# Two-layer hybrid trunk: convolution, state-space, attention and mixture-of-experts feed-forward

A Trainium2 kernel in raw Bass, and a series of changes to it. Each change is traced through the code, then its result is given.

The kernel runs one instruction stream per engine, and counting semaphores alone order those streams. Weights stream into slots of `ring` that `PLAN` assigns, while GpSimd multiplies and folds the later `ada_w` chunks into `aacc`. For each layer the tensor engine fills PSUM banks of `ps` with norm sums, projections, attention scores, state-space products and output pairs. The scalar engine applies activations and evacuates the projections, and the vector engine does the normalizations, convolutions, merges and residuals. A dense feed-forward block follows layer 0's mixing part, a routed loop over eight experts follows layer 1's, and a final norm ends the kernel.

## The inputs

The reference program's inputs, by name, type and shape:

~~~text
x: float32 [1, 256, 1024]
c: float32 [1, 1024]
norm1_w: float32 [2, 1024]
norm2_w: float32 [2, 1024]
ada_w: float32 [2, 1024, 6144]
ada_b: float32 [2, 6144]
w_in: float32 [2, 1024, 8208]
conf_conv_w: float32 [2, 31, 512]
conf_conv_b: float32 [2, 512]
conf_ln_w: float32 [2, 512]
conf_ln_b: float32 [2, 512]
conf_out: float32 [2, 512, 1024]
ssm_conv_w: float32 [2, 4, 1536]
ssm_conv_b: float32 [2, 1536]
ssm_dt_bias: float32 [2, 16]
ssm_A_log: float32 [2, 16]
ssm_D: float32 [2, 16]
ssm_norm_w: float32 [2, 1024]
ssm_out: float32 [2, 1024, 1024]
attn_out: float32 [2, 512, 1024]
mix_out: float32 [2, 1024, 1024]
ffn_w_gate: float32 [1, 1024, 2816]
ffn_w_up: float32 [1, 1024, 2816]
ffn_w_down: float32 [1, 2816, 1024]
moe_router_w: float32 [1, 1024, 8]
moe_router_b: float32 [1, 8]
moe_w_gate: float32 [1, 8, 1024, 3584]
moe_w_up: float32 [1, 8, 1024, 3584]
moe_w_down: float32 [1, 8, 3584, 1024]
final_norm_w: float32 [1024]
~~~

## The kernel

This version passes the check below. Parts that the changes do not touch are left out, as marked.

~~~python
import concourse.bass as bass
from concourse import mybir
from contextlib import ExitStack
P = 128
D_MODEL, SEQ, DEPTH = 1024, 256, 2
KT = D_MODEL // P
TT = SEQ // P
CONF_WIDTH, CONF_TAPS = 512, 31
CT = CONF_WIDTH // P
HEADS_S, GROUPS = 16, 2
DI = 1024
XT = 12
SSM_TAPS = 4
HEADS_A, DH = 8, 64
IN_WIDTH = 8208
DT_COL = 3584
FFN_DENSE, FFN_EXPERT, EXPERTS = 2816, 3584, 8
EPS = 1e-6
NEG = -1e30
PADC = CONF_TAPS - 1
VAL, GLU, Z, XBC, Q, K, V, GATE = 0, 4, 8, 16, 28, 32, 36, 40
W_CHUNKS = 32
LOOPED = 12
ADA_CHUNKS = 24
ADA_FIRST = 8
SLOTS = 6
ADA_SLOTS = 2
HALF = 64
SIZES = (HALF, 128, 160, 192, 256)
GD, GE = FFN_DENSE // 256, FFN_EXPERT // 256
R_N1, R_N2, R_ADA, R_CB, R_LW, R_LB, R_SB, R_SN, R_FN = 0, 8, 16, 64, 68, 72, 76, 88, 96
ROWS = 104
# ... lines 33 to 52 left out
def trunk(nc, x, c, norm1_w, norm2_w, ada_w, ada_b, w_in, conf_conv_w, conf_conv_b, conf_ln_w, conf_ln_b, conf_out,
# ... lines 54 to 57 left out
    ALU, ACT, AX = mybir.AluOpType, mybir.ActivationFunctionType, mybir.AxisListType
    ds = bass.ds
    ORDER, PLAN, LAST, FILLS = ring_plan()
    moe_w_gate, moe_w_up, moe_w_down = moe_w_gate[0], moe_w_up[0], moe_w_down[0]
    ctx = ExitStack()
    with ctx:
        def sb(name, shape, dt=fp32):
            return ctx.enter_context(nc.sbuf_tensor(name, shape, dt))
        def sem(name):
            return ctx.enter_context(nc.semaphore(name))
# ... lines 68 to 107 left out
        ps = ctx.enter_context(nc.psum_tensor("ps", [P, 8, 512], fp32))
# ... lines 109 to 269 left out
        def slot_of(key):
            s, n, _ = PLAN[key]
            return s, 16 * n
        def wide(s):
            return ring[:, s, :].rearrange("p (k n) -> p k n", k=8)
        def half(s):
            return ring[:, s, :].rearrange("p (k n) -> p k n", k=4)
        def rows2(s):
            return ring[:, s, :].rearrange("p (j n) -> p j n", j=2)
# ... lines 279 to 292 left out
            def columns(w, col, width):
                return w[:, col:col + width].rearrange("(k p) n -> p k n", p=P)
# ... lines 295 to 327 left out
            def expert_loads(e, g, b):
                sp.wait_ge(gu_s, e * (2 * GE) + g * 2 + 2 * GD - 2)
                col = g * 256
                sp.dma_start(wide(b), moe_w_gate[ds(e, 1)].rearrange("e (k p) n -> p (e k) n", p=P)[:, :, ds(col, 256)]
                             ).then_inc(full[b], 16)
                sp.dma_start(wide(2 + b), moe_w_up[ds(e, 1)].rearrange("e (k p) n -> p (e k) n", p=P)[:, :, ds(col, 256)]
                             ).then_inc(full[2 + b], 16)
            def expert_down(e, g, b):
                sp.wait_ge(dn_s, e * GE + g + DN0 + GD - 1)
                q = e * GE + g
                sp.dma_start(rows2(4 + b), moe_w_down.rearrange("e r n -> (e r) n")[ds(q * 256, 256), :]
                             .rearrange("(j p) n -> p j n", p=P)).then_inc(full[4 + b], 16)
# ... lines 340 to 346 left out
                        expert_down(e, i * 2 + b - 1, 1 - b)
                expert_down(e, GE - 1, 1)
            for t in range(TT):
                sp.wait_ge(o_s, 2 * t + 2)
                sp.dma_start(out[0, t * P:(t + 1) * P, :], o_tm[:, t, :]).then_inc(od_s, 16)
            sp.wait_ge(od_s, 16 * TT)
        @block.gpsimd
        def _(pool):
            g = nc.gpsimd
            g.memset(ident[:, :], 0.0).then_inc(pcst, 1)
            pool.wait_ge(pcst, 1)
            g.affine_select(out=ident[:, :], in_=ident[:, :], compare_op=ALU.not_equal, fill=1.0, base=0,
                            pattern=[[-1, P]], channel_multiplier=1).then_inc(cst_s, 1)
            g.memset(ones[:, :], 1.0).then_inc(pcst, 1)
            g.memset(amask[:, :], 0.0).then_inc(pcst, 1)
            g.iota(slot_i[:, :], pattern=[[1, SEQ]], base=0, channel_multiplier=0).then_inc(pcst, 1)
            pool.wait_ge(pcst, 4)
            g.affine_select(out=triu[:, :], in_=ones[:, :], compare_op=ALU.is_ge, fill=0.0, base=0,
                            pattern=[[1, P]], channel_multiplier=-1).then_inc(cst_s, 1)
            g.affine_select(out=striu[:, :], in_=ones[:, :], compare_op=ALU.is_gt, fill=0.0, base=0,
                            pattern=[[1, P]], channel_multiplier=-1).then_inc(cst_s, 1)
            for c0 in (0, 256):
                g.affine_select(out=amask[:, c0:c0 + P], in_=amask[:, c0:c0 + P], compare_op=ALU.is_ge, fill=NEG,
                                base=0, pattern=[[-1, P]], channel_multiplier=1).then_inc(cst_s, 1)
            g.tensor_copy(slot_f[:, :], slot_i[:, :]).then_inc(cst_s, 1)
            g.memset(cpad[:, :, :], 0.0).then_inc(cst_s, 1)
            def ada_load(n):
                i = n - ADA_FIRST
                l, a, slot = n // ADA_CHUNKS, n % ADA_CHUNKS, (n + 1) % ADA_SLOTS
                if i < ADA_SLOTS:
                    pool.wait_ge(aacc_s, (2, ADA_FIRST)[i])
                else:
                    pool.wait_ge(apool_s, i - ADA_SLOTS + 1)
                g.dma_start(aring[:, slot, :].rearrange("p (k n) -> p k n", k=KT),
                            ada_w[l][:, 256 * a:256 * a + 256].rearrange("(k p) n -> p k n", p=P)
                            ).then_inc(afull[slot], 16)
            steps = 0
            for n in range(ADA_FIRST, ADA_FIRST + ADA_SLOTS):
                ada_load(n)
            pool.wait_ge(ccol_s, 1)
            for n in range(ADA_FIRST, DEPTH * ADA_CHUNKS):
                a, slot = n % ADA_CHUNKS, (n + 1) % ADA_SLOTS
                if n == ADA_CHUNKS:
                    pool.wait_ge(mg_s, 12)
                pool.wait_ge(afull[slot], 16 * ((n - ADA_FIRST) // ADA_SLOTS + 1))
                w = aring[:, slot, :].rearrange("p (k n) -> p k n", k=KT)
                last = g.tensor_tensor(w, w, ccol[:, :].unsqueeze(2).broadcast_to([P, KT, 256]), ALU.mult)
                for half_k in (4, 2, 1):
                    last.then_inc(pstep, 1)
                    steps += 1
                    pool.wait_ge(pstep, steps)
                    dst = w[:, 0:half_k, :] if half_k > 1 else aacc[:, a, :].unsqueeze(1)
                    last = g.tensor_tensor(dst, w[:, 0:half_k, :], w[:, half_k:2 * half_k, :], ALU.add)
                last.then_inc(apool_s, 1)
                if n + ADA_SLOTS < DEPTH * ADA_CHUNKS:
                    ada_load(n + ADA_SLOTS)
        CONSTS = 7
        def param_loads(layer):
            def rows(v):
                return v.rearrange("(m p) -> m p", p=P)
            for l in (layer,):
                for src, r in ((norm1_w[l], R_N1), (norm2_w[l], R_N2), (ada_b[l], R_ADA), (conf_conv_b[l], R_CB),
                               (conf_ln_w[l], R_LW), (conf_ln_b[l], R_LB), (ssm_conv_b[l], R_SB),
                               (ssm_norm_w[l], R_SN), (final_norm_w, R_FN)):
                    v = rows(src)
                    yield prow[r:r + v.shape[0], l, :], v
                yield cwrow[0:CONF_TAPS * CT, l, :], conf_conv_w[l].rearrange("k (m p) -> (k m) p", p=P)
                yield swrow[0:SSM_TAPS * XT, l, :], ssm_conv_w[l].rearrange("k (m p) -> (k m) p", p=P)
            for l in (layer,):
                yield wdt[:, l, :, :], w_in[l][:, DT_COL:DT_COL + HEADS_S].rearrange("(k p) n -> p k n", p=P)
                yield dtb[:, l, :], ssm_dt_bias[l:l + 1, :].broadcast_to([P, HEADS_S])
                yield alog[:, l, :], ssm_A_log[l:l + 1, :].broadcast_to([P, HEADS_S])
                yield dall[:, l, :], ssm_D[l:l + 1, :].broadcast_to([P, HEADS_S])
            if layer == 0:
                return
            yield rw[:, :, :], moe_router_w[0].rearrange("(k p) n -> p k n", p=P)
            yield rb[:, :], moe_router_b[0:1, :].broadcast_to([P, EXPERTS])
        N_PARAMS = [15, 15 + 2]
        @block.tensor
        def _(pe):
            mm = nc.tensor.matmul
            pe.wait_ge(cst_s, 1)
            pe.wait_ge(c_in_s, 16)
            nc.tensor.transpose(ps[:, 7, 0:KT], crow, ident[0:KT, 0:KT]).then_inc(ctr_s, 1)
            pe.wait_ge(x_in_s, 32)
            for m in range(KT):
                for t in range(TT):
                    last = nc.tensor.transpose(ps[:, m // 2, (m % 2) * SEQ + t * P:(m % 2) * SEQ + (t + 1) * P],
                                               x_in[:, t, m * P:(m + 1) * P], ident[:, :])
            last.then_inc(xtr_s, 1)
            pe.wait_ge(cst_s, CONSTS)
            def param_columns(l):
                pe.wait_ge(par_s[l], 16 * N_PARAMS[l])
                nc.tensor.transpose(ps[:, 5 + l, 0:ROWS], prow[0:ROWS, l, :], ident[0:ROWS, 0:ROWS])
                nc.tensor.transpose(ps[:, 5 + l, 128:128 + CONF_TAPS * CT], cwrow[0:CONF_TAPS * CT, l, :],
                                    ident[0:CONF_TAPS * CT, 0:CONF_TAPS * CT])
                nc.tensor.transpose(ps[:, 5 + l, 256:256 + SSM_TAPS * XT], swrow[0:SSM_TAPS * XT, l, :],
                                    ident[0:SSM_TAPS * XT, 0:SSM_TAPS * XT]).then_inc(prow_s, 1)
            def norm_sums(ni):
                pe.wait_ge(sq_s, ni + 1)
                for k in range(KT):
                    last = mm(ps[:, 2, 0:SEQ], ones[:, :], sq[:, k, :], start=(k == 0), stop=(k == KT - 1))
                last.then_inc(st_s, 1)
            def ada_transpose(l, q):
                n = ADA_CHUNKS // 2 * l + q
                if l == 0 and 2 * q < ADA_FIRST:
                    pe.wait_ge(aacc_s, 2 * q + 2)
                else:
                    pe.wait_ge(apool_s, ADA_CHUNKS * l + 2 * q + 2 - ADA_FIRST)
                if n >= 2:
                    pe.wait_ge(ared_s, n - 1)
                for j in range(4):
                    last = nc.tensor.transpose(ps[:, 3 + q % 2, j * P:(j + 1) * P],
                                               aacc[:, 2 * q + j // 2, (j % 2) * P:(j % 2 + 1) * P], ident[:, :])
                last.then_inc(atr_s, 1)
            def w_chunk(l, n, s, fill):
                pe.wait_ge(full[s], fill)
                for j in range(2):
                    for k in range(KT):
                        last = mm(ps[:, n % 2, j * SEQ:(j + 1) * SEQ], wide(s)[:, k, j * P:(j + 1) * P], hT[:, k, :],
                                  start=(k == 0), stop=(k == KT - 1))
                last.then_inc(proj_s, 1)
            def scores(l, h):
                if h >= 2:
                    pe.wait_ge(msk_s, HEADS_A * l + h - 1)
                p0 = DH * (h % 2)
                q, k = proj[p0:p0 + DH, Q + h // 2, :], proj[p0:p0 + DH, K + h // 2, :]
                mm(ps[:, 3 + h % 2, 0:P], q[:, 0:P], k[:, 0:P], start=True, stop=True)
                mm(ps[:, 3 + h % 2, P:P + SEQ], q[:, P:SEQ], k[:, :], start=True, stop=True).then_inc(sc_s, 1)
            def probs_transpose(l, h):
                pe.wait_ge(pr_s, HEADS_A * l + h + 1)
                for i in range(3):
                    last = nc.tensor.transpose(ps[:, 5 + h % 2, i * P:(i + 1) * P], sc[:, h % 2, (0, 1, 2)[i] * P:
                                               ((0, 1, 2)[i] + 1) * P], ident[:, :])
                last.then_inc(ptr_s, 1)
# ... lines 482 to 499 left out
            def y_batch(l, k):
# ... lines 501 to 512 left out
                last.then_inc(y_s, 1)
            def out_pair(l, idx, s, view, kk, cols, rhs):
                pair = 16 * l + idx
                if pair >= 2:
                    pe.wait_ge(mg_s, pair - 1)
                for j in range(2):
                    for k in range(kk):
                        last = mm(ps[:, idx % 2, j * SEQ:(j + 1) * SEQ], view(s)[:, k, (cols + j) * P:(cols + j + 1) * P],
                                  rhs[:, k, :], start=(k == 0), stop=(k == kk - 1))
                last.then_inc(om_s, 1)
            def gate_up(g_slot, u_slot, j, x_src, n, first=False):
                for w, c0 in ((g_slot, 0), (u_slot, SEQ)):
# ... lines 525 to 530 left out
            def down(slot, b, n, first, stop):
                for j in range(2):
                    for t in range((n + P - 1) // P):
                        rows = min(P, n - t * P)
                        for hf in range(2):
                            dst = ps[0:rows, 2 + 2 * t + hf, :] if rows > HALF else ps[HALF * hf:HALF * hf + rows, 4, :]
                            last = mm(dst, hm[:, b, j, t * P:t * P + rows],
                                      rows2(slot)[:, j, hf * 512:(hf + 1) * 512],
                                      start=(first and j == 0), stop=(stop and j == 1))
                last.then_inc(dn_s, 1)
            for l in range(DEPTH):
                norm_sums(2 * l)
                if l == 0:
                    param_columns(0)
                    for q in range(ADA_FIRST // 2):
                        ada_transpose(0, q)
                for t in range(TT):
                    for k in range(KT):
                        if t == 0:
                            pe.wait_ge(h_s, 2 * KT * l + k + 1)
                        last = mm(ps[:, 2, 256 + t * HEADS_S:256 + (t + 1) * HEADS_S], hT[:, k, t * P:(t + 1) * P],
                                  wdt[:, l, k, :], start=(k == 0), stop=(k == KT - 1))
                last.then_inc(dtmm_s, 1)
                with pe.Fori(0, LOOPED // SLOTS) as i:
                    for b in range(SLOTS):
                        s, f, _ = PLAN[("w", l, b)]
                        pe.wait_ge(ev_s, i * SLOTS + W_CHUNKS * l + b + 1)
                        w_chunk(l, b, s, i * 16 + 16 * f)
                def w_next(n):
                    pe.wait_ge(ev_s, W_CHUNKS * l + n + 1)
                    w_chunk(l, n, *slot_of(("w", l, n)))
                if l == 0:
                    param_columns(1)
                for n in range(LOOPED, 16):
                    w_next(n)
                pe.wait_ge(cv_s, CV0 + (l + 1) * CT * CONF_TAPS)
                for k in range(CT):
                    last = mm(ps[:, 2, 0:SEQ], ones[:, :], cacc[:, k, :], start=(k == 0), stop=(k == CT - 1))
                last.then_inc(cm_s, 1)
                w_next(16)
                w_next(17)
                w_next(18)
                if l == 0:
                    for q in range(ADA_FIRST // 2, ADA_CHUNKS // 2):
                        ada_transpose(0, q)
                    pe.wait_ge(ared_s, ADA_CHUNKS // 2)
                pe.wait_ge(xsil_s, 3 * (l + 1))
                for t in range(TT):
# ... lines 579 to 588 left out
                for cc in range(TT):
                    mm(ps[:, 2, 336 + cc * HEADS_S:336 + (cc + 1) * HEADS_S], triu[:, :], dts[:, 4, cc, :],
                       start=True, stop=True)
                mm(ps[:, 2, 368:384], ones[:, :], dts[:, 4, 0, :], start=True, stop=True).then_inc(ac_s, 1)
                w_next(19)
                pe.wait_ge(csq_s, l + 1)
# ... lines 595 to 655 left out
                for idx in range(4):
                    s, n = slot_of(("ssm", l, idx))
                    pe.wait_ge(full[s], n)
                    out_pair(l, 8 + idx, s, wide, KT, 0, proj[:, Z:Z + 8, :])
                pe.wait_ge(mg_s, 16 * l + 12)
                for idx in range(4):
                    s, n = slot_of(("mix", l, idx))
# ... lines 663 to 708 left out
            mm(ps[:, 1, 16:24], ones[:, :], mask[:, 0, :], start=True, stop=False)
            mm(ps[:, 1, 16:24], ones[:, :], mask[:, 1, :], start=False, stop=True).then_inc(cum_s, 1)
            C_BASE, PER = KT, 1 + 2 * KT
            def gather(free_at):
                for m in range(KT):
                    pe.wait_ge(cf_s, free_at + m)
                    for t in range(TT):
                        last = mm(ps[:, 6 + (m + 1) % 2, 0:SEQ], h_tm[:, t, m * P:(m + 1) * P], p_m[:, t, :],
                                  start=(t == 0), stop=(t == TT - 1))
                    last.then_inc(c_s, 1)
# ... lines 719 to 723 left out
            with pe.Fori(0, EXPERTS) as e:
# ... lines 725 to 727 left out
                def small_expert():
# ... lines 729 to 738 left out
                    def group_down(gi, b, tiles, groups, first, stop):
                        pe.wait_ge(hm_s, tiles + HM0)
                        nc.tensor.transpose(ps[:, 4 + b, 0:P], hsm[:, b, :], ident[:, :]).then_inc(ht_s, 1)
                        pe.wait_ge(full[4 + b], gi * 16 + 16 * FILLS[4 + b] + 16)
                        pe.wait_ge(hte_s, groups)
# ... lines 744 to 772 left out
                    def group(gi, b, wait_tiles):
                        pe.wait_ge(full[b], gi * 16 + 16 * FILLS[b] + 16)
                        pe.wait_ge(full[2 + b], gi * 16 + 16 * FILLS[2 + b] + 16)
                        for j in range(2):
                            pe.wait_ge(hm_s, wait_tiles + j + 1)
                            gate_up(b, 2 + b, j, xg, n)
                    def group_down(gi, b, tiles, first, stop):
                        pe.wait_ge(full[4 + b], gi * 16 + 16 * FILLS[4 + b] + 16)
                        pe.wait_ge(hm_s, tiles + HM0)
                        down(4 + b, b, n, first, stop)
# ... lines 783 to 818 left out
            norm_sums(2 * DEPTH)
            pe.wait_ge(h_s, (2 * DEPTH + 1) * KT)
            for t in range(TT):
                for m in range(KT):
# ... lines 823 to 825 left out
                        last.then_inc(fin_s, 1)
        @block.scalar
        def _(act):
            a_ = nc.scalar.activation
            steps = [0]
            def then_wait(ins):
                steps[0] += 1
                ins.then_inc(ast, 1)
                act.wait_ge(ast, steps[0])
            act.wait_ge(ctr_s, 1)
            a_(ccol[:, :], ps[:, 7, 0:KT], ACT.Silu).then_inc(ccol_s, 1)
            for l in range(DEPTH):
                for dst, src in param_loads(l):
                    act.dma_start(dst, src).then_inc(par_s[l], 16)
            def norm(ni):
                act.wait_ge(x_s, ni + 1)
                a_(sq[:, :, :], xT[:, :, :], ACT.Square).then_inc(sq_s, 1)
                act.wait_ge(var_s, ni + 1)
                a_(rs[:, 1, :], rs[:, 0, :], ACT.Sqrt).then_inc(sd_s, 1)
            def shift(ni, factor, shift_cols):
                for m in range(KT):
                    act.wait_ge(nx_s, KT * ni + m + 1)
                    a_(hT[:, m, :], sq[:, m, :], ACT.Identity, bias=shift_cols[:, m:m + 1],
                       scale=factor[:, m:m + 1]).then_inc(h_s, 1)
            def evac(l, n):
                act.wait_ge(proj_s, W_CHUNKS * l + n + 1)
                a_(proj[:, 2 * n:2 * n + 2, :], ps[:, n % 2, :].rearrange("p (a b) -> p a b", a=2),
                   ACT.Copy).then_inc(ev_s, 1)
# ... lines 854 to 865 left out
            for l in range(DEPTH):
# ... lines 867 to 879 left out
                for q in range(3):
                    act.wait_ge(xv_s, 3 * l + q + 1)
                    a_(xc[:, 4 * q:4 * q + 4, :], xc[:, 4 * q:4 * q + 4, :], ACT.Silu).then_inc(xsil_s, 1)
                evac(l, 17)
                a_(proj[:, Z:Z + 8, :], proj[:, Z:Z + 8, :], ACT.Silu).then_inc(zs_s, 1)
                act.wait_ge(cx_s, l + 1)
                a_(csq[:, :, :], cacc[:, :, :], ACT.Square).then_inc(csq_s, 1)
# ... lines 887 to 903 left out
                def lmat_exp(k):
                    act.wait_ge(seg_s, 8 * l + k + 1)
                    if k % 2:
                        a_(cdec[:, :, :], ps[:, 3 + k % 2, :].rearrange("p (a b) -> p a b", a=4), ACT.Exp)
                    a_(seg[:, k % 2, :, :], seg[:, k % 2, :, :], ACT.Exp).then_inc(ls_s, 1)
# ... lines 909 to 943 left out
                if l == 0:
                    for T in range(2 * GD):
                        act.wait_ge(gu_s, T + 1)
                        a_(sil[:, T % 2, :], ps[:, T % 2, 0:SEQ], ACT.Silu).then_inc(sil_s, 1)
                    act.wait_ge(dn_s, DN0 + GD)
                    evac_y(SEQ)
# ... lines 950 to 957 left out
            with act.Fori(0, EXPERTS) as e:
                count = act.value_load(cnt[0:1, ds(e, 1)], min_val=0, max_val=SEQ)
                def expert(n):
                    if n == HALF:
                        with act.Fori(0, GE // 2) as i:
                            for b in range(2):
                                act.wait_ge(gu_s, e * (2 * GE) + i * 4 + 2 * GD + 2 * b + 2)
                                for j in range(2):
                                    a_(sil[:, b, HALF * j:HALF * (j + 1)], ps[:, b, HALF * j:HALF * (j + 1)],
                                       ACT.Silu).then_inc(sil_s, 1)
                        act.wait_ge(dn_s, e * GE + DN0 + GD + GE)
                        evac_y(n)
                        return
                    with act.Fori(0, GE) as i:
                        for j in range(2):
                            act.wait_ge(gu_s, e * (2 * GE) + i * 2 + 2 * GD + j + 1)
                            a_(sil[:, j, 0:n], ps[:, j, 0:n], ACT.Silu).then_inc(sil_s, 1)
                    act.wait_ge(dn_s, e * GE + DN0 + GD + GE)
                    evac_y(n)
                by_size(act, count, expert)
            norm(2 * DEPTH)
            for m in range(KT):
                act.wait_ge(nx_s, KT * 2 * DEPTH + m + 1)
                a_(hT[:, m, :], sq[:, m, :], ACT.Copy, scale=pcol[:, 0, R_FN + m:R_FN + m + 1]).then_inc(h_s, 1)
            for q in range(2 * TT):
# ... lines 983 to 985 left out
        def _(dve):
            v = nc.vector
            steps = [0]
            def then_wait(ins):
                steps[0] += 1
                ins.then_inc(vst, 1)
                dve.wait_ge(vst, steps[0])
# ... lines 993 to 996 left out
            then_wait(v.memset(cntf[:, :], 0.0))
            dve.wait_ge(ccol_s, 1)
            def bc(ap, n):
                return ap.unsqueeze(1).broadcast_to([P, n, ap.shape[-1]])
            def ada_pair(a):
                for k in range(KT):
                    for i in (a, a + 1):
                        w = ada_first[i].rearrange("p (k n) -> p k n", k=KT)[:, k, :]
                        if k == 0:
                            dve.wait_ge(afirst[i], 16)
                            ins = v.tensor_scalar(aacc[:, i, :], w, ccol[:, 0:1], None, ALU.mult)
                        else:
                            dve.wait_ge(vst, steps[0] - (0 if i > a and k == KT - 1 else 1))
                            ins = v.scalar_tensor_tensor(aacc[:, i, :], w, ccol[:, k:k + 1], aacc[:, i, :],
                                                         ALU.mult, ALU.add)
                        if k < KT - 1:
                            steps[0] += 1
                            ins.then_inc(vst, 1)
                        else:
                            ins.then_inc(aacc_s, 1)
            def modulation(l, q0, q1):
                for q in range(q0, q1):
                    dve.wait_ge(atr_s, ADA_CHUNKS // 2 * l + q + 1)
                    v.tensor_reduce(modc[:, 4 * q:4 * q + 4], ps[:, 3 + q % 2, :].rearrange("p (a b) -> p a b", a=4),
                                    AX.X, ALU.add).then_inc(ared_s, 1)
                dve.wait_ge(ared_s, ADA_CHUNKS // 2 * l + q1)
                c0, c1 = 4 * q0, 4 * q1
                then_wait(v.tensor_tensor(modc[:, c0:c1], modc[:, c0:c1], pcol[:, l, R_ADA + c0:R_ADA + c1], ALU.add))
            def factor(l, part):
                s0, w0 = (8, R_N1) if part == 0 else (32, R_N2)
                then_wait(v.scalar_tensor_tensor(acolw[:, part, :], modc[:, s0:s0 + KT], 1.0,
                                                 pcol[:, l, w0:w0 + KT], ALU.add, ALU.mult))
            def rms(ni):
                rms_inverse(ni)
                rms_scale(ni)
            def rms_inverse(ni):
                dve.wait_ge(st_s, ni + 1)
                v.tensor_scalar(rs[:, 0, :], ps[:, 2, 0:SEQ], 1.0 / D_MODEL, EPS, ALU.mult, ALU.add).then_inc(var_s, 1)
                dve.wait_ge(sd_s, ni + 1)
                then_wait(v.reciprocal(rs[:, 2, :], rs[:, 1, :]))
            def rms_scale(ni):
                for m in range(KT):
                    v.tensor_tensor(sq[:, m, :], xT[:, m, :], rs[:, 2, :], ALU.mult).then_inc(nx_s, 1)
            def head_scores(l, h):
                b, n = h % 2, HEADS_A * l + h
                dve.wait_ge(sc_s, n + 1)
                if n >= 2:
                    dve.wait_ge(ptr_s, n - 1)
                v.scalar_tensor_tensor(sc[:, b, :], ps[:, 3 + b, 0:384], DH ** -0.5, amask[:, :],
                                       ALU.mult, ALU.add).then_inc(msk_s, 1)
                dve.wait_ge(msk_s, n + 1)
                v.reduce_max(smx[:, b, 0, 0:1], sc[:, b, 0:P], AX.X)
                then_wait(v.reduce_max(smx[:, b, 0, 1:2], sc[:, b, P:384], AX.X))
                v.tensor_scalar(smx[:, b, 1, :], smx[:, b, 0, :], -1.0, None, ALU.mult).then_inc(mx_s, 1)
            def head_probs(l, h):
                b, n = h % 2, HEADS_A * l + h
                dve.wait_ge(ex_s, n + 1)
                then_wait(v.reciprocal(smx[:, b, 3, :], smx[:, b, 2, :]))
                v.tensor_scalar(sc[:, b, 0:P], sc[:, b, 0:P], smx[:, b, 3, 0:1], None, ALU.mult)
                v.tensor_scalar(sc[:, b, P:384], sc[:, b, P:384], smx[:, b, 3, 1:2], None, ALU.mult).then_inc(pr_s, 1)
# ... lines 1057 to 1072 left out
            def y_out(l, hb):
                dve.wait_ge(y_s, 8 * l + 2 * hb + 2)
                for j in range(2):
                    m = 2 * hb + j
                    last = v.scalar_tensor_tensor(xc[:, m, :], xc[:, m, :], dcol[:, l, m:m + 1],
                                                  ps[:, 5 + hb % 2, j * SEQ:(j + 1) * SEQ], ALU.mult, ALU.add)
                then_wait(last)
                z = proj[:, Z + 2 * hb:Z + 2 * hb + 2, :]
                v.tensor_tensor(z, xc[:, 2 * hb:2 * hb + 2, :], z, ALU.mult).then_inc(yz_s, 1)
            def residual(l, idx, first_col):
                for j in range(2):
                    m = 2 * idx + j
                    last = v.scalar_tensor_tensor(xT[:, m, :], ps[:, idx % 2, j * SEQ:(j + 1) * SEQ],
                                                  modc[:, first_col + m:first_col + m + 1], xT[:, m, :],
                                                  ALU.mult, ALU.add)
                return last
            ada_pair(0)
            ada_pair(2)
            dve.wait_ge(xtr_s, 1)
            for b in range(4):
                last = v.tensor_copy(xT[:, 2 * b:2 * b + 2, :], ps[:, b, :].rearrange("p (a b) -> p a b", a=2))
            last.then_inc(x_s, 1)
            ada_pair(4)
            ada_pair(6)
            def params(l):
                dve.wait_ge(prow_s, l + 1)
                v.tensor_copy(pcol[:, l, :], ps[:, 5 + l, 0:ROWS])
                v.tensor_copy(cwcol[:, l, :], ps[:, 5 + l, 128:128 + CONF_TAPS * CT])
                v.tensor_copy(swcol[:, l, :], ps[:, 5 + l, 256:256 + SSM_TAPS * XT]).then_inc(pcol_s, 1)
                dve.wait_ge(pcol_s, l + 1)
                dve.wait_ge(par_s[l], 16 * N_PARAMS[l])
                for hh in range(2):
                    p0 = DH * hh
                    v.tensor_copy(dcol[p0:p0 + DH, l, :], dall[p0:p0 + DH, l, hh:HEADS_S:2])
            for l in range(DEPTH):
                if l == 0:
                    rms_inverse(0)
                    params(0)
                    modulation(0, 0, ADA_FIRST // 2)
                    factor(0, 0)
                    rms_scale(0)
                else:
                    factor(l, 0)
                    rms(2 * l)
                dve.wait_ge(dtmm_s, l + 1)
                then_wait(v.tensor_tensor(dts[:, 0, :, :], ps[:, 2, 256:288].rearrange("p (a b) -> p a b", a=2),
                                          bc(dtb[:, l, :], TT), ALU.add))
                then_wait(v.tensor_scalar(dts[:, 3, :, :], dts[:, 0, :, :], -1.0, None, ALU.mult))
                v.tensor_tensor(dts[:, 1, :, :], dts[:, 0, :, :], dts[:, 3, :, :], ALU.max).then_inc(dtin_s, 1)
                dve.wait_ge(dtln_s, l + 1)
                then_wait(v.scalar_tensor_tensor(dts[:, 3, :, :], dts[:, 0, :, :], 0.0, dts[:, 2, :, :], ALU.max, ALU.add))
                v.scalar_tensor_tensor(dts[:, 4, :, :], dts[:, 3, :, :], -1.0, bc(alog[:, l, :], TT),
                                       ALU.mult, ALU.mult).then_inc(dt_s, 1)
# ... lines 1126 to 1130 left out
                for m in range(CT):
                    v.tensor_scalar(cacc[:, m, :], cpad[:, m, 0:SEQ], cwcol[:, l, m:m + 1],
                                    pcol[:, l, R_CB + m:R_CB + m + 1], ALU.mult, ALU.add).then_inc(cv_s, 1)
                C0 = CV0 + l * CT * CONF_TAPS
                with dve.Fori(1, CONF_TAPS) as k:
                    for m in range(CT):
                        dve.wait_ge(cv_s, k * CT + C0 + m + 1 - CT)
                        v.scalar_tensor_tensor(cacc[:, m, :], cpad[:, m, ds(k, SEQ)], cwcol[:, l, ds(k * CT + m, 1)],
                                               cacc[:, m, :], ALU.mult, ALU.add).then_inc(cv_s, 1)
                if l == 0:
                    params(1)
                for q in range(3):
                    dve.wait_ge(ev_s, 2 + W_CHUNKS * l + XBC // 2 + 2 * q + 2)
                    for tap in range(SSM_TAPS - 1, -1, -1):
                        sh = SSM_TAPS - 1 - tap
                        for m in range(4 * q, 4 * q + 4):
                            w = swcol[:, l, tap * XT + m:tap * XT + m + 1]
                            if sh == 0:
                                last = v.tensor_scalar(xc[:, m, :], proj[:, XBC + m, :], w,
                                                       pcol[:, l, R_SB + m:R_SB + m + 1], ALU.mult, ALU.add)
                            else:
                                last = v.scalar_tensor_tensor(xc[:, m, sh:], proj[:, XBC + m, 0:SEQ - sh], w,
                                                              xc[:, m, sh:], ALU.mult, ALU.add)
                        if sh < SSM_TAPS - 1:
                            then_wait(last)
                    last.then_inc(xv_s, 1)
                dve.wait_ge(cm_s, l + 1)
                then_wait(v.tensor_scalar(rs[:, 2, :], ps[:, 2, 0:SEQ], 1.0 / CONF_WIDTH, None, ALU.mult))
                v.tensor_tensor(cacc[:, :, :], cacc[:, :, :], bc(rs[:, 2, :], CT), ALU.subtract).then_inc(cx_s, 1)
                if l == 0:
                    modulation(0, ADA_FIRST // 2, ADA_CHUNKS // 2)
                factor(l, 1)
                dve.wait_ge(ac_s, l + 1)
                then_wait(v.tensor_copy(acum[:, :, :], ps[:, 2, 336:368].rearrange("p (a b) -> p a b", a=2)))
                v.tensor_tensor(dec[:, 0, :], ps[:, 2, 368:384], acum[:, 0, :], ALU.subtract).then_inc(acs_s, 1)
                dve.wait_ge(cvar_s, l + 1)
                v.tensor_scalar(rs[:, 0, :], ps[:, 2, 0:SEQ], 1.0 / CONF_WIDTH, EPS, ALU.mult, ALU.add).then_inc(cvr_s, 1)
                dve.wait_ge(csd_s, l + 1)
                then_wait(v.reciprocal(rs[:, 2, :], rs[:, 1, :]))
                v.tensor_tensor(cacc[:, :, :], cacc[:, :, :], bc(rs[:, 2, :], CT), ALU.mult).then_inc(cn_s, 1)
                dve.wait_ge(cb_s, l + 1)
                v.tensor_tensor(cbm[:, :, :, :].rearrange("p a b c -> p (a b) c"),
                                ps[:, 7, :].rearrange("p (a b) -> p a b", a=4), bc(triu[:, :], 4),
                                ALU.mult).then_inc(cbm_s, 1)
                for i in range(1, 5):
                    for h in (2 * i - 2, 2 * i - 1):
                        head_scores(l, h)
                    for h in (2 * i - 2, 2 * i - 1):
                        head_probs(l, h)
                    if i == 1:
# ... lines 1181 to 1190 left out
                    v.tensor_copy(ao[:, i - 1, :], ps[:, 7, (i - 1) % 2 * SEQ:(i - 1) % 2 * SEQ + SEQ]).then_inc(ao_s, 1)
                for k in range(8):
                    seg_of(l, k)
                    lmat(l, k)
                    if k >= 2 and k % 2 == 0:
                        y_out(l, k // 2 - 1)
                dve.wait_ge(zs_s, l + 1)
                y_out(l, 3)
                dve.wait_ge(gate_s, 3 * (l + 1))
                for idx in range(4):
                    dve.wait_ge(om_s, 16 * l + idx + 1)
                    v.tensor_tensor(merged[:, 2 * idx:2 * idx + 2, :], ps[:, idx % 2, :].rearrange("p (a b) -> p a b", a=2),
                                    proj[:, GATE + 2 * idx:GATE + 2 * idx + 2, :], ALU.mult).then_inc(mg_s, 1)
                dve.wait_ge(gst_s, l + 1)
                v.tensor_scalar(gr[:, 0, :, :], ps[:, 7, :].rearrange("p (a b) -> p a b", a=2), 1.0 / 512, EPS,
                                ALU.mult, ALU.add).then_inc(gv_s, 1)
                dve.wait_ge(gsd_s, l + 1)
                then_wait(v.reciprocal(gr[:, 2, :, :], gr[:, 1, :, :]))
                for m in range(KT):
                    last = v.scalar_tensor_tensor(proj[:, Z + m, :], proj[:, Z + m, :], pcol[:, l, R_SN + m:R_SN + m + 1],
                                                  gr[:, 2, m // 4, :], ALU.mult, ALU.mult)
                last.then_inc(gn_s, 1)
                for idx, g0 in [(i, GATE + 16) for i in range(4)] + [(i, GATE + 8) for i in range(4)]:
                    n = 4 + idx + (4 if g0 == GATE + 8 else 0)
                    dve.wait_ge(om_s, 16 * l + n + 1)
                    g = proj[:, g0 + 2 * idx:g0 + 2 * idx + 2, :]
                    then_wait(v.tensor_tensor(g, ps[:, idx % 2, :].rearrange("p (a b) -> p a b", a=2), g, ALU.mult))
                    v.tensor_tensor(merged[:, 2 * idx:2 * idx + 2, :], merged[:, 2 * idx:2 * idx + 2, :], g,
                                    ALU.add).then_inc(mg_s, 1)
                for idx in range(4):
                    dve.wait_ge(om_s, 16 * l + 12 + idx + 1)
                    last = residual(l, idx, 16)
                    last.then_inc(mg_s, 1)
                dve.wait_ge(mg_s, 16 * (l + 1))
                dve.sem_inc(x_s, 1)
                rms(2 * l + 1)
                if l == 0:
                    for T in range(2 * GD):
# ... lines 1229 to 1233 left out
                    for m in range(KT):
                        dve.wait_ge(c_s, m + 1)
                        v.scalar_tensor_tensor(xT[:, m, :], ps[:, 6 + m % 2, 0:SEQ], modc[:, 40 + m:41 + m], xT[:, m, :],
                                               ALU.mult, ALU.add).then_inc(cf_s, 1)
                    dve.wait_ge(cf_s, CF0 + KT)
                    dve.sem_inc(x_s, 1)
                    modulation(1, 0, ADA_CHUNKS // 2)
            R = [rt[:, i, :, :] for i in range(20)]
            dve.wait_ge(lg_s, 1)
            then_wait(v.tensor_tensor(R[0], ps[:, 0, 0:16].rearrange("p (a b) -> p a b", a=2), bc(rb[:, :], TT), ALU.add))
            then_wait(v.tensor_scalar(R[1], bc(slot_f[:, 0:EXPERTS], TT), -1.0, float(EXPERTS), ALU.mult, ALU.add))
            logits = R[0]
            for pick, (m_, mask_) in enumerate(((2, 10), (3, 11))):
# ... lines 1247 to 1251 left out
                if pick == 0:
                    then_wait(v.scalar_tensor_tensor(R[7], R[10], NEG, logits, ALU.mult, ALU.add))
                    logits = R[7]
            v.tensor_tensor(R[12], R[10], R[11], ALU.add).then_inc(mk_s, 1)
            v.tensor_tensor(rt[:, 8, :, 0:1], rt[:, 3, :, 0:1], rt[:, 2, :, 0:1], ALU.subtract).then_inc(re_s, 1)
            dve.wait_ge(rx_s, 1)
            then_wait(v.tensor_scalar(rt[:, 8, :, 2:3], rt[:, 8, :, 1:2], 1.0, None, ALU.add))
            then_wait(v.reciprocal(rt[:, 8, :, 3:4], rt[:, 8, :, 2:3]))
            then_wait(v.tensor_tensor(rt[:, 8, :, 4:5], rt[:, 8, :, 1:2], rt[:, 8, :, 3:4], ALU.mult))
            then_wait(v.tensor_tensor(R[13], R[10], rt[:, 8, :, 3:4].broadcast_to([P, TT, EXPERTS]), ALU.mult))
            then_wait(v.tensor_tensor(R[14], R[11], rt[:, 8, :, 4:5].broadcast_to([P, TT, EXPERTS]), ALU.mult))
            then_wait(v.tensor_tensor(gate9[:, :, 0:EXPERTS], R[13], R[14], ALU.add))
            dve.wait_ge(cum_s, 1)
            v.tensor_copy(cntf[0:1, 0:EXPERTS], ps[0:1, 1, 16:24])
            then_wait(v.scalar_tensor_tensor(R[15], ps[:, 1, 0:16].rearrange("p (a b) -> p a b", a=2), 1.0, R[12],
                                             ALU.add, ALU.mult))
            v.tensor_copy(cnt[:, :], cntf[:, :]).then_inc(rk_s, 1)
            v.tensor_scalar(key9[:, :, 0:EXPERTS], R[15], -1.0, None, ALU.add).then_inc(rk_s, 1)
            dve.wait_ge(rk_s, 2)
            for t in range(TT):
# ... lines 1272 to 1291 left out
                    def multiply(b, tiles, groups):
                        dve.wait_ge(dn_s, groups + 1)
                        dve.wait_ge(sil_s, tiles + 2)
                        for j in range(2):
                            v.tensor_tensor(hsm[:, b, HALF * j:HALF * (j + 1)], sil[:, b, HALF * j:HALF * (j + 1)],
                                            ps[:, b, P + HALF * j:P + HALF * (j + 1)], ALU.mult).then_inc(hm_s, 1)
                    def evacuate(b, groups):
                        dve.wait_ge(ht_s, groups)
                        v.tensor_copy(hm[:, b, 0, 0:P], ps[:, 4 + b, 0:P]).then_inc(hte_s, 1)
# ... lines 1301 to 1327 left out
                def next_tokens():
                    dve.wait_ge(cf_s, e * PER + CF0 + C1 + 1 + KT)
                    v.tensor_copy(xg[:, :, :], xg_next[:, :, :]).then_inc(xg_s, 1)
                def hidden(n):
                    def multiply(b, downs, tiles):
                        dve.wait_ge(dn_s, downs)
                        for j in range(2):
                            dve.wait_ge(sil_s, tiles + j + 1)
                            v.tensor_tensor(hm[:, b, j, 0:n], sil[:, j, 0:n], ps[:, j, SEQ:SEQ + n],
                                            ALU.mult).then_inc(hm_s, 1)
# ... lines 1338 to 1352 left out
_INS = ['x', 'c', 'norm1_w', 'norm2_w', 'ada_w', 'ada_b', 'w_in', 'conf_conv_w', 'conf_conv_b', 'conf_ln_w',
# ... lines 1354 to 1356 left out
def kernel(**inputs):
# ... lines 1358 to 1362 left out
    for name in _INS:
        a = np.ascontiguousarray(inputs[name])
        arrays[f"in_{name}"] = a
        args.append(nc.dram_tensor(f"in_{name}", a.shape, mybir.dt.from_np(a.dtype), kind="ExternalInput").ap())
    out = nc.dram_tensor("out_0", (1, SEQ, D_MODEL), mybir.dt.float32, kind="ExternalOutput").ap()
# ... lines 1368 to 1371 left out
~~~

## The check

Each version is built for the chip and then run in the instruction-level simulator with its race detector on. The run must end, and the outputs must be finite and agree with the reference within bounds. A version can fail by a data race (a PSUM bank conflict among them), a semaphore race, a deadlock, NaN or inf, wrong values, a read of memory that it has not written, or a refusal by the build. The simulator fills memory that was never written with NaN and refuses most reads of bytes that still belong to an earlier tile.

## Change 1, to the kernel above

~~~diff
--- before.py
+++ after.py
@@ -539,11 +539,11 @@
                                       start=(first and j == 0), stop=(stop and j == 1))
                 last.then_inc(dn_s, 1)
             for l in range(DEPTH):
-                norm_sums(2 * l)
                 if l == 0:
-                    param_columns(0)
+                    pe.wait_ge(x_s, 1)
                     for q in range(ADA_FIRST // 2):
                         ada_transpose(0, q)
+                norm_sums(2 * l)
                 for t in range(TT):
                     for k in range(KT):
                         if t == 0:
@@ -559,8 +559,6 @@
                 def w_next(n):
                     pe.wait_ge(ev_s, W_CHUNKS * l + n + 1)
                     w_chunk(l, n, *slot_of(("w", l, n)))
-                if l == 0:
-                    param_columns(1)
                 for n in range(LOOPED, 16):
                     w_next(n)
                 pe.wait_ge(cv_s, CV0 + (l + 1) * CT * CONF_TAPS)
~~~

On the tensor engine, the change drops both `param_columns` calls and, for layer 0, puts a wait on `x_s` and the first four `ada_transpose` calls ahead of `norm_sums(0)`. Two things are to be checked: whether `ared_s` can reach the counts `ada_transpose` waits for while `rms_inverse(0)` waits on `st_s`, and whether `prow_s` is still incremented for each wait in `params`.

On the tensor engine, layer 0 now runs `pe.wait_ge(x_s, 1)`, then `ada_transpose(0, q)` for q = 0 to 3, then `norm_sums(0)`. With l = 0, n equals q, so q = 2 meets `pe.wait_ge(ared_s, n - 1)` with threshold 1. `ared_s` rises on the reduces of `modulation(0, 0, ADA_FIRST // 2)`. The vector engine issues those after `rms_inverse(0)`, which opens with `dve.wait_ge(st_s, ni + 1)`, threshold 1. The first `st_s` increment sits on the last matmul of `norm_sums(0)`.

The circle closes in three steps. The tensor engine stands at q = 2 with `ared_s` at 0. The vector engine stands in `rms_inverse(0)` with `st_s` at 0. `norm_sums(0)` stands behind q = 2 in the tensor stream, so neither count can move.

At the second place there is another fault: `params(0)` waits for `prow_s` at 1, and the deleted `param_columns(0)` call carried that increment. It is not met first, because `rms_inverse(0)` precedes `params(0)` in the vector stream and already blocks.

Verdict: it deadlocks.

Result: the version deadlocked.

~~~text
DeadlockException: Deadlock detected!
simulate(): machine quiescent with 27 timeline(s) still parked — deadlock:
  core 0 I-5388: parked on SemWait { wait: SyncWait { sync_type: semaphore, id: 118, ant_name: Some("norm_var"), wait_mode: sem_ge_imm, wait_value: Some(1), wait_reg: None }, receive_overhead_ns: 8 }
  core 0 I-5390: parked on DeviceAcquire { device: Engine { engine: Activation, component: WAIT_STAGE }, role: OTHER, parts: DeviceParts { mask: 65535, mode: 0 } }
  core 0 I-5392: parked on DeviceAcquire { device: Engine { engine: Activation, component: WAIT_STAGE }, role: OTHER, parts: DeviceParts { mask: 65535, mode: 0 } }
  core 0 I-5394: parked on DeviceAcquire { device: Engine { engine: Activation, component: WAIT_STAGE }, role: OTHER, parts: DeviceParts { mask: 65535, mode: 0 } }
[cut]
~~~

## Change 2, to the kernel above

~~~diff
--- before.py
+++ after.py
@@ -1157,9 +1157,6 @@
                 dve.wait_ge(cm_s, l + 1)
                 then_wait(v.tensor_scalar(rs[:, 2, :], ps[:, 2, 0:SEQ], 1.0 / CONF_WIDTH, None, ALU.mult))
                 v.tensor_tensor(cacc[:, :, :], cacc[:, :, :], bc(rs[:, 2, :], CT), ALU.subtract).then_inc(cx_s, 1)
-                if l == 0:
-                    modulation(0, ADA_FIRST // 2, ADA_CHUNKS // 2)
-                factor(l, 1)
                 dve.wait_ge(ac_s, l + 1)
                 then_wait(v.tensor_copy(acum[:, :, :], ps[:, 2, 336:368].rearrange("p (a b) -> p a b", a=2)))
                 v.tensor_tensor(dec[:, 0, :], ps[:, 2, 368:384], acum[:, 0, :], ALU.subtract).then_inc(acs_s, 1)
@@ -1168,6 +1165,9 @@
                 dve.wait_ge(csd_s, l + 1)
                 then_wait(v.reciprocal(rs[:, 2, :], rs[:, 1, :]))
                 v.tensor_tensor(cacc[:, :, :], cacc[:, :, :], bc(rs[:, 2, :], CT), ALU.mult).then_inc(cn_s, 1)
+                if l == 0:
+                    modulation(0, ADA_FIRST // 2, ADA_CHUNKS // 2)
+                factor(l, 1)
                 dve.wait_ge(cb_s, l + 1)
                 v.tensor_tensor(cbm[:, :, :, :].rearrange("p a b c -> p (a b) c"),
                                 ps[:, 7, :].rearrange("p (a b) -> p a b", a=4), bc(triu[:, :], 4),
@@ -1197,26 +1197,33 @@
                 dve.wait_ge(zs_s, l + 1)
                 y_out(l, 3)
                 dve.wait_ge(gate_s, 3 * (l + 1))
-                for idx in range(4):
+                def merge_conf(idx):
                     dve.wait_ge(om_s, 16 * l + idx + 1)
                     v.tensor_tensor(merged[:, 2 * idx:2 * idx + 2, :], ps[:, idx % 2, :].rearrange("p (a b) -> p a b", a=2),
                                     proj[:, GATE + 2 * idx:GATE + 2 * idx + 2, :], ALU.mult).then_inc(mg_s, 1)
+                def merge_add(n, idx, g0):
+                    dve.wait_ge(om_s, 16 * l + n + idx + 1)
+                    g = proj[:, g0 + 2 * idx:g0 + 2 * idx + 2, :]
+                    then_wait(v.tensor_tensor(g, ps[:, idx % 2, :].rearrange("p (a b) -> p a b", a=2), g, ALU.mult))
+                    v.tensor_tensor(merged[:, 2 * idx:2 * idx + 2, :], merged[:, 2 * idx:2 * idx + 2, :], g,
+                                    ALU.add).then_inc(mg_s, 1)
+                for idx in range(3):
+                    merge_conf(idx)
                 dve.wait_ge(gst_s, l + 1)
                 v.tensor_scalar(gr[:, 0, :, :], ps[:, 7, :].rearrange("p (a b) -> p a b", a=2), 1.0 / 512, EPS,
                                 ALU.mult, ALU.add).then_inc(gv_s, 1)
+                merge_conf(3)
                 dve.wait_ge(gsd_s, l + 1)
                 then_wait(v.reciprocal(gr[:, 2, :, :], gr[:, 1, :, :]))
+                merge_add(4, 0, GATE + 16)
                 for m in range(KT):
                     last = v.scalar_tensor_tensor(proj[:, Z + m, :], proj[:, Z + m, :], pcol[:, l, R_SN + m:R_SN + m + 1],
                                                   gr[:, 2, m // 4, :], ALU.mult, ALU.mult)
                 last.then_inc(gn_s, 1)
-                for idx, g0 in [(i, GATE + 16) for i in range(4)] + [(i, GATE + 8) for i in range(4)]:
-                    n = 4 + idx + (4 if g0 == GATE + 8 else 0)
-                    dve.wait_ge(om_s, 16 * l + n + 1)
-                    g = proj[:, g0 + 2 * idx:g0 + 2 * idx + 2, :]
-                    then_wait(v.tensor_tensor(g, ps[:, idx % 2, :].rearrange("p (a b) -> p a b", a=2), g, ALU.mult))
-                    v.tensor_tensor(merged[:, 2 * idx:2 * idx + 2, :], merged[:, 2 * idx:2 * idx + 2, :], g,
-                                    ALU.add).then_inc(mg_s, 1)
+                for idx in range(1, 4):
+                    merge_add(4, idx, GATE + 16)
+                for idx in range(4):
+                    merge_add(8, idx, GATE + 8)
                 for idx in range(4):
                     dve.wait_ge(om_s, 16 * l + 12 + idx + 1)
                     last = residual(l, idx, 16)
~~~

On the vector engine, the change moves the second layer-0 `modulation` call and `factor(l, 1)` below the `cn_s` increment, and interleaves `merge_conf` and `merge_add` steps with the `gr` normalization. Two things are to be checked: whether `ac_s` can be incremented before that `modulation` raises `ared_s`, and whether `mg_s` and `om_s` still advance in `out_pair` order before `gn_s`.

The tensor engine issues `ada_transpose(0, q)` for q = 4 to 11 after `w_next(18)`. The matmul carrying `.then_inc(ac_s, 1)` comes further down, behind `pe.wait_ge(ared_s, ADA_CHUNKS // 2)`. Each of these transposes waits for `ared_s` at q - 1: 3 for q = 4, 4 for q = 5, 5 for q = 6. The call `modulation(0, 0, ADA_FIRST // 2)` supplies four increments. The fifth is the q = 4 reduce of the second `modulation` call, which the diff places below `dve.wait_ge(ac_s, l + 1)`.

So the vector engine waits for `ac_s` at 1 while it holds 0. The tensor engine waits at q = 6 for `ared_s` at 5 while it holds 4. The `ac_s` matmul is behind q = 6, and the fifth reduce is behind the `ac_s` wait. Neither engine can advance.

Before `gn_s`, `merge_conf(0)` to `merge_conf(3)` and `merge_add(4, 0, GATE + 16)` wait for `om_s` at 1 to 5 in ascending order, each raising `mg_s` once. That order matches `out_pair`, but the vector engine never gets there.

Verdict: it deadlocks.

Result: the version deadlocked.

~~~text
DeadlockException: Deadlock detected!
simulate(): machine quiescent with 37 timeline(s) still parked — deadlock:
  core 0 I-109: parked on SemWait { wait: SyncWait { sync_type: semaphore, id: 145, ant_name: Some("proj_mm"), wait_mode: sem_ge_imm, wait_value: Some(20), wait_reg: None }, receive_overhead_ns: 0 }
  core 0 I-1216: parked on DeviceAcquire { device: Engine { engine: PE, component: WAIT_STAGE }, role: OTHER, parts: DeviceParts { mask: 65535, mode: 0 } }
  core 0 I-1216: parked on SemWait { wait: SyncWait { sync_type: semaphore, id: 138, ant_name: Some("ada_reduced"), wait_mode: sem_ge_imm, wait_value: Some(5), wait_reg: None }, receive_overhead_ns: 29 }
  core 0 I-1217: parked on DeviceAcquire { device: Engine { engine: PE, component: WAIT_STAGE }, role: OTHER, parts: DeviceParts { mask: 65535, mode: 0 } }
[cut]
~~~

## Change 3, to the kernel above

~~~diff
--- before.py
+++ after.py
@@ -353,14 +353,13 @@
         @block.gpsimd
         def _(pool):
             g = nc.gpsimd
+            g.memset(ones[:, :], 1.0).then_inc(pcst, 1)
             g.memset(ident[:, :], 0.0).then_inc(pcst, 1)
-            pool.wait_ge(pcst, 1)
-            g.affine_select(out=ident[:, :], in_=ident[:, :], compare_op=ALU.not_equal, fill=1.0, base=0,
-                            pattern=[[-1, P]], channel_multiplier=1).then_inc(cst_s, 1)
-            g.memset(ones[:, :], 1.0).then_inc(pcst, 1)
             g.memset(amask[:, :], 0.0).then_inc(pcst, 1)
             g.iota(slot_i[:, :], pattern=[[1, SEQ]], base=0, channel_multiplier=0).then_inc(pcst, 1)
             pool.wait_ge(pcst, 4)
+            g.affine_select(out=ident[:, :], in_=ident[:, :], compare_op=ALU.not_equal, fill=1.0, base=0,
+                            pattern=[[-1, P]], channel_multiplier=1).then_inc(cst_s, 1)
             g.affine_select(out=triu[:, :], in_=ones[:, :], compare_op=ALU.is_ge, fill=0.0, base=0,
                             pattern=[[1, P]], channel_multiplier=-1).then_inc(cst_s, 1)
             g.affine_select(out=striu[:, :], in_=ones[:, :], compare_op=ALU.is_gt, fill=0.0, base=0,
@@ -425,7 +424,7 @@
         @block.tensor
         def _(pe):
             mm = nc.tensor.matmul
-            pe.wait_ge(cst_s, 1)
+            pe.wait_ge(cst_s, CONSTS)
             pe.wait_ge(c_in_s, 16)
             nc.tensor.transpose(ps[:, 7, 0:KT], crow, ident[0:KT, 0:KT]).then_inc(ctr_s, 1)
             pe.wait_ge(x_in_s, 32)
~~~

The change sets `ones` first, moves the `affine_select` on `ident` after the shared `pcst` wait, and makes the tensor engine wait for `CONSTS` on `cst_s` before its first transpose. Two things are to be checked: whether `pcst` reaching 4 covers every buffer the `affine_select` calls read, and whether `cst_s` can reach `CONSTS` without any tensor-engine work.

Four GpSimd instructions now carry `.then_inc(pcst, 1)` ahead of `pool.wait_ge(pcst, 4)`: the memsets of `ones`, `ident` and `amask`, and the `iota` into `slot_i`. Four increments of 1 are exactly the threshold, so the wait passes only when all four have completed. The selects below it read `ident`, `ones`, `ones` and `amask` twice, and `tensor_copy` reads `slot_i`. Every one of those inputs is covered.

`cst_s` then gets one increment each from the selects of `ident`, `triu` and `striu`, two from the `c0` loop over `amask`, one from the `slot_f` copy and one from the `cpad` memset. That makes 7, equal to `CONSTS`. The one wait before them in the GpSimd stream is on `pcst`, which GpSimd raises itself.

The waits that do depend on the tensor engine come later in that stream: `aacc_s` in `ada_load`, `pool.wait_ge(ccol_s, 1)` and `pool.wait_ge(mg_s, 12)`. So `pe.wait_ge(cst_s, CONSTS)` is met, the `crow` transpose raises `ctr_s`, and Silu raises `ccol_s`, which frees the vector engine and GpSimd.

Verdict: it passes the check.

Result: the version passed the check.

## Change 4, to the kernel above

~~~diff
--- before.py
+++ after.py
@@ -832,11 +832,12 @@
                 steps[0] += 1
                 ins.then_inc(ast, 1)
                 act.wait_ge(ast, steps[0])
-            act.wait_ge(ctr_s, 1)
-            a_(ccol[:, :], ps[:, 7, 0:KT], ACT.Silu).then_inc(ccol_s, 1)
             for l in range(DEPTH):
                 for dst, src in param_loads(l):
                     act.dma_start(dst, src).then_inc(par_s[l], 16)
+                if l == 0:
+                    act.wait_ge(ctr_s, 1)
+                    a_(ccol[:, :], ps[:, 7, 0:KT], ACT.Silu).then_inc(ccol_s, 1)
             def norm(ni):
                 act.wait_ge(x_s, ni + 1)
                 a_(sq[:, :, :], xT[:, :, :], ACT.Square).then_inc(sq_s, 1)
~~~

On the scalar engine, the change issues layer 0's `param_loads` before the `ctr_s` wait and the Silu into `ccol`, leaving layer 1's loads after them. Two things are to be checked: whether `ps[:, 7, 0:KT]` still holds the transposed `crow` when the later Silu reads it, and whether `ctr_s` is raised without depending on layer 1's `par_s` loads.

The tensor engine writes `ps[:, 7, 0:KT]` with the `crow` transpose, and its next transposes put `x_in` at `ps[:, m // 2, ...]` for m = 0 to 7, which is banks 0 to 3. `norm_sums(0)` then waits for `sq_s` at 1. That increment is on the Square in `norm(0)`, after `act.wait_ge(x_s, ni + 1)`. The vector engine raises `x_s` only past `dve.wait_ge(ccol_s, 1)`, and `ccol_s` is the Silu's own completion. Nothing from `norm_sums(0)` onward can touch bank 7 before the Silu has read it.

`ctr_s` is raised by that same first transpose, which waits for `cst_s` at 1 and `c_in_s` at 16. The tensor engine's `par_s` waits are inside `param_columns`, called after `norm_sums(0)`. The 15 `act.dma_start` calls of layer 0 carry no wait of their own, so the scalar engine gets past them to `ctr_s`.

With l = 0 the Silu is issued once, raising `ccol_s` to 1, and layer 1's 17 loads follow. `par_s` still ends at 240 and 272, the counts waited for.

Verdict: it passes the check.

Result: the version passed the check.
